# A change to a kernel

A Trainium2 kernel in Tile for eight cores. Each change is traced through the code before it is run; then its result is given, and at the end why.

## The reference

~~~python
import jax, jax.numpy as jnp
from jax import lax
import numpy as np
D_MODEL = 1024
BATCH = 1
SEQ = 512
DEPTH = 1
N_META = 16
D_RNN = 1024
N_RNN_HEADS = 4
RNN_HEAD_DIM = D_RNN // N_RNN_HEADS
RNN_CONV_WIDTH = 4
RG_LRU_C = 8.0
D_CONV = 1024
CONV_WIDTH = 31
D_FF = 2816
FFN_RESIDUAL_WEIGHT = 0.5
EPS = 1e-6
IN_SIZES = (D_RNN, D_RNN, D_CONV, D_CONV, D_MODEL, D_MODEL)
IN_TOTAL = sum(IN_SIZES)
IN_SPLITS = tuple(int(v) for v in np.cumsum(IN_SIZES)[:-1])
kernel_name = "hybrid_rglru_conformer_macaron"
def rmsnorm(x, g):
    xf = x.astype(jnp.float32)
    y = xf * lax.rsqrt(jnp.mean(xf * xf, axis=-1, keepdims=True) + EPS)
    return (y * g.astype(jnp.float32)).astype(x.dtype)
def layernorm(x, g, b):
    xf = x.astype(jnp.float32)
    mu = jnp.mean(xf, axis=-1, keepdims=True)
    var = jnp.mean(jnp.square(xf - mu), axis=-1, keepdims=True)
    y = (xf - mu) * lax.rsqrt(var + EPS)
    return (y * g.astype(jnp.float32) + b.astype(jnp.float32)).astype(x.dtype)
def swiglu_ffn(h, w_gu, w_down):
    gate, up = jnp.split(h @ w_gu, 2, axis=-1)
    return (jax.nn.silu(gate) * up) @ w_down
def causal_depthwise_conv(x, w, b):
    k_width, channels = w.shape
    out = lax.conv_general_dilated(
        x, w[:, None, :].astype(x.dtype), window_strides=(1,), padding=((k_width - 1, 0),),
        dimension_numbers=("NWC", "WIO", "NWC"), feature_group_count=channels)
    return out + b
def rg_lru(x, w_a, b_a, w_x, b_x, lam):
    bsz, t_len, _ = x.shape
    xb = x.reshape(bsz, t_len, N_RNN_HEADS, RNN_HEAD_DIM)
    r = jax.nn.sigmoid((jnp.einsum("bthi,hij->bthj", xb, w_a).reshape(bsz, t_len, D_RNN) + b_a).astype(jnp.float32))
    i = jax.nn.sigmoid((jnp.einsum("bthi,hij->bthj", xb, w_x).reshape(bsz, t_len, D_RNN) + b_x).astype(jnp.float32))
    log_a = -RG_LRU_C * r * jax.nn.softplus(-lam.astype(jnp.float32))
    a = jnp.exp(log_a)
    u = jnp.sqrt(-jnp.expm1(2.0 * log_a)) * (i * x.astype(jnp.float32))
    def combine(left, right):
        a_l, h_l = left
        a_r, h_r = right
        return a_l * a_r, a_r * h_l + h_r
    _, h = lax.associative_scan(combine, (a, u), axis=1)
    return h.astype(x.dtype)
def token_mixer(h, w_in, b_in, rnn_conv_w, rnn_conv_b, rg_w_a, rg_b_a, rg_w_x, rg_b_x, rg_lambda,
                rnn_w_proj, conv_dw_w, conv_dw_b, conv_ln_g, conv_ln_b, conv_w_proj, conv_b_proj, w_out):
    proj = h @ w_in + b_in
    x_rnn, y_rnn, glu_v, glu_g, gate_a, gate_b = jnp.split(proj, IN_SPLITS, axis=-1)
    xr = causal_depthwise_conv(x_rnn, rnn_conv_w, rnn_conv_b)
    xr = rg_lru(xr, rg_w_a, rg_b_a, rg_w_x, rg_b_x, rg_lambda)
    y_a = (xr * jax.nn.gelu(y_rnn)) @ rnn_w_proj
    v = glu_v * jax.nn.sigmoid(glu_g)
    v = causal_depthwise_conv(v, conv_dw_w, conv_dw_b)
    v = jax.nn.silu(layernorm(v, conv_ln_g, conv_ln_b))
    y_b = v @ conv_w_proj + conv_b_proj
    merged = jax.nn.sigmoid(gate_a) * y_a + jax.nn.sigmoid(gate_b) * y_b
    return merged @ w_out
def setup_float32(seed: int = 0) -> dict:
    key = jax.random.key(0)
    ks = iter(jax.random.split(key, 40))
    L = DEPTH
    f32 = jnp.float32
    def nrm(shape, fan_in):
        return jax.random.normal(next(ks), shape, f32) * (fan_in ** -0.5)
    def gain(shape):
        return 1.0 + 0.02 * jax.random.normal(next(ks), shape, f32)
    def bias(shape):
        return 0.01 * jax.random.normal(next(ks), shape, f32)
    x = jax.random.normal(next(ks), (BATCH, SEQ, D_MODEL), f32)
    meta_tokens = jax.random.normal(next(ks), (N_META, D_MODEL), f32)
    u = jax.random.uniform(next(ks), (L, D_RNN), f32, minval=0.9, maxval=0.999)
    s = u ** (1.0 / RG_LRU_C)
    rg_lambda = jnp.log(s) - jnp.log1p(-s)
    return {
        "x": x,
        "meta_tokens": meta_tokens,
        "ffn1_norm": gain((L, D_MODEL)),
        "ffn1_w_gu": nrm((L, D_MODEL, 2 * D_FF), D_MODEL),
        "ffn1_w_down": nrm((L, D_FF, D_MODEL), D_FF),
        "mix_norm": gain((L, D_MODEL)),
        "w_in": nrm((L, D_MODEL, IN_TOTAL), D_MODEL),
        "b_in": bias((L, IN_TOTAL)),
        "rnn_conv_w": nrm((L, RNN_CONV_WIDTH, D_RNN), RNN_CONV_WIDTH),
        "rnn_conv_b": bias((L, D_RNN)),
        "rg_w_a": nrm((L, N_RNN_HEADS, RNN_HEAD_DIM, RNN_HEAD_DIM), RNN_HEAD_DIM),
        "rg_b_a": bias((L, D_RNN)),
        "rg_w_x": nrm((L, N_RNN_HEADS, RNN_HEAD_DIM, RNN_HEAD_DIM), RNN_HEAD_DIM),
        "rg_b_x": bias((L, D_RNN)),
        "rg_lambda": rg_lambda,
        "rnn_w_proj": nrm((L, D_RNN, D_MODEL), D_RNN),
        "conv_dw_w": nrm((L, CONV_WIDTH, D_CONV), CONV_WIDTH),
        "conv_dw_b": bias((L, D_CONV)),
        "conv_ln_g": gain((L, D_CONV)),
        "conv_ln_b": bias((L, D_CONV)),
        "conv_w_proj": nrm((L, D_CONV, D_MODEL), D_CONV),
        "conv_b_proj": bias((L, D_MODEL)),
        "w_out": nrm((L, D_MODEL, D_MODEL), D_MODEL),
        "ffn2_norm": gain((L, D_MODEL)),
        "ffn2_w_gu": nrm((L, D_MODEL, 2 * D_FF), D_MODEL),
        "ffn2_w_down": nrm((L, D_FF, D_MODEL), D_FF),
        "final_norm": gain((D_MODEL,)),
    }
def reference_float32(x, meta_tokens, ffn1_norm, ffn1_w_gu, ffn1_w_down, mix_norm, w_in, b_in,
              rnn_conv_w, rnn_conv_b, rg_w_a, rg_b_a, rg_w_x, rg_b_x, rg_lambda, rnn_w_proj,
              conv_dw_w, conv_dw_b, conv_ln_g, conv_ln_b, conv_w_proj, conv_b_proj, w_out,
              ffn2_norm, ffn2_w_gu, ffn2_w_down, final_norm):
    bsz = x.shape[0]
    meta = jnp.broadcast_to(meta_tokens.astype(x.dtype)[None], (bsz, N_META, x.shape[-1]))
    h = jnp.concatenate([meta, x], axis=1)
    for l in range(DEPTH):
        h = h + FFN_RESIDUAL_WEIGHT * swiglu_ffn(rmsnorm(h, ffn1_norm[l]), ffn1_w_gu[l], ffn1_w_down[l])
        h = h + token_mixer(rmsnorm(h, mix_norm[l]), w_in[l], b_in[l], rnn_conv_w[l], rnn_conv_b[l],
                            rg_w_a[l], rg_b_a[l], rg_w_x[l], rg_b_x[l], rg_lambda[l], rnn_w_proj[l],
                            conv_dw_w[l], conv_dw_b[l], conv_ln_g[l], conv_ln_b[l], conv_w_proj[l],
                            conv_b_proj[l], w_out[l])
        h = h + FFN_RESIDUAL_WEIGHT * swiglu_ffn(rmsnorm(h, ffn2_norm[l]), ffn2_w_gu[l], ffn2_w_down[l])
    return rmsnorm(h, final_norm)[:, N_META:, :]
_drawn_inputs = setup_float32
def setup_float32(seed=0):
    import zlib
    import numpy as np
    out = dict(_drawn_inputs(seed))
    spreads = {}
    factors = {'ffn1_norm': 6.797,
     'mix_norm': 6.013,
     'b_in': 10.436,
     'rnn_conv_b': 13.279,
     'rg_b_a': 64.0,
     'rg_b_x': 53.579,
     'conv_dw_b': 64.0,
     'conv_ln_g': 64.0,
     'conv_ln_b': 200.0,
     'conv_b_proj': 200.0,
     'ffn2_norm': 22.102,
     'final_norm': 21.979}
    for name, (base, spread) in spreads.items():
        noise = np.random.default_rng([zlib.crc32(name.encode()), seed]).standard_normal(out[name].shape)
        drawn = base * np.exp(spread * noise) if base else spread * noise
        out[name] = __import__('jax').numpy.asarray(drawn.astype(out[name].dtype))
    for name, factor in factors.items():
        out[name] = (out[name] * factor).astype(out[name].dtype)
    return out
def setup_inputs():
    return {k: jnp.asarray(v).astype(jnp.bfloat16) for k, v in setup_float32(0).items()}
def reference(**inputs):
    out = reference_float32(**{k: v.astype(jnp.float32) for k, v in inputs.items()})
    return jax.tree.map(lambda v: v.astype(jnp.bfloat16), out)
~~~

## The kernel

This version passes the check below.

~~~python
import concourse.bass as bass
from concourse import mybir
BF = mybir.dt.bfloat16
F32 = mybir.dt.float32
I32 = mybir.dt.int32
A = mybir.AluOpType
F = mybir.ActivationFunctionType
ALL = ("core_a", "core_b", "hbm")
HEAD = ("core_a", "core_b")
G8 = [list(range(8))]
EPS = 1e-6
P = 128
NB = 33
TH = 8 * NB
FF = 352
MS = [(0, 128), (128, 128), (256, 96)]
(V_G1, V_GM, V_LG, V_LB, V_CBP, V_G2, V_GF) = (0, 8, 16, 24, 32, 40, 48)
V_BX, V_B = 56, 58
V_RCB, V_RCW, V_DWB, V_BA, V_BI, V_LAM, V_DW = 63, 65, 73, 74, 75, 76, 77
NV = 108
def input_shard_spec():
    return {
        "ffn1_w_down": (None, ALL, None),
        "ffn2_w_down": (None, ALL, None),
        "rnn_conv_w": (None, None, HEAD),
        "rnn_conv_b": (None, HEAD),
        "rg_w_a": (None, HEAD, None, "hbm"),
        "rg_w_x": (None, HEAD, None, "hbm"),
        "rg_b_a": (None, ALL),
        "rg_b_x": (None, ALL),
        "rg_lambda": (None, ALL),
        "conv_dw_w": (None, None, ALL),
        "conv_dw_b": (None, ALL),
    }
def kernel(tc, ins, outs):
    nc = tc.nc
    out = outs[0]
    spid = nc.sync.partition_id()
    apid = nc.scalar.partition_id()
    vpid = nc.vector.partition_id()
    with tc.sbuf_pool(name="w", bufs=1) as wp, tc.sbuf_pool(name="s", bufs=1) as sp, tc.sbuf_pool(
        name="t", bufs=2
    ) as tp, tc.sbuf_pool(name="b", bufs=2) as bp, tc.sbuf_pool(name="u", bufs=1) as up, tc.psum_pool(name="mm", bufs=5) as mmp, tc.psum_pool(name="sm", bufs=2) as smp, tc.psum_pool(
        name="st", bufs=1
    ) as stp:
        def mm_tile(name="mm", dt=F32, n=512):
            return mmp.tile([P, n], dt, name=name, tag="mm")
        x, meta = ins["x"], ins["meta_tokens"]
        xt = [[sp.tile([88, 1024], BF, name=f"x{h}{i}") for i in range(3)] for h in range(2)]
        rows = sp.tile([P, P], BF, name="rows")
        nc.gpsimd.memset(rows[:], 0.0)
        def load_x(h):
            for i in range(3):
                t0 = h * TH + i * 88 - 16
                if t0 < 0:
                    nc.sync.dma_start(out=xt[h][i][0:16, :], in_=meta[:, :])
                    nc.sync.dma_start(out=xt[h][i][16:88, :], in_=x[0, 0:72, :])
                else:
                    nc.sync.dma_start(out=xt[h][i][:], in_=x[0, t0 : t0 + 88, :])
        load_x(0)
        def vrow(r, src, n):
            nc.scalar.dma_start(out=rows[r : r + n, :], in_=src)
        def v8(name):
            a = ins[name]
            a = a[0, :] if len(a.shape) == 2 else a[:]
            return a.rearrange("(c p) -> c p", p=P)
        vrow(V_G1, v8("ffn1_norm"), 8)
        b_in = ins["b_in"][0, :]
        vrow(V_BX, b_in[bass.ds((apid // 2) * 256, 256)].rearrange("(c p) -> c p", p=P), 2)
        vrow(V_B, b_in.rearrange("(s n) -> s n", s=6)[1:6, bass.ds(apid * 128, 128)], 5)
        vrow(V_GM, v8("mix_norm"), 8)
        vrow(V_LG, v8("conv_ln_g"), 8)
        vrow(V_LB, v8("conv_ln_b"), 8)
        vrow(V_CBP, v8("conv_b_proj"), 8)
        vrow(V_G2, v8("ffn2_norm"), 8)
        vrow(V_GF, v8("final_norm"), 8)
        vrow(V_RCB, v8("rnn_conv_b"), 2)
        vrow(V_RCW, ins["rnn_conv_w"][0].rearrange("k (c p) -> (k c) p", p=P), 8)
        vrow(V_DWB, ins["conv_dw_b"][:, :], 1)
        vrow(V_BA, ins["rg_b_a"][:, :], 1)
        vrow(V_BI, ins["rg_b_x"][:, :], 1)
        vrow(V_LAM, ins["rg_lambda"][:, :], 1)
        vrow(V_DW, ins["conv_dw_w"][0], 31)
        def load_w(name, src, k, n, tag=None):
            t = wp.tile([P, k, n], BF, name=name, tag=tag or name)
            nc.sync.dma_start(out=t[:], in_=src.rearrange("(k p) n -> p k n", p=P))
            return t
        def load_ffn(pre):
            w = ins[pre + "_w_gu"][0]
            wg = load_w(pre + "g", w[:, bass.ds(spid * FF, FF)], 8, FF, "fg")
            wu = load_w(pre + "u", w[:, bass.ds(spid * FF + 2816, FF)], 8, FF, "fu")
            wd = wp.tile([P, 3, 1024], BF, name=pre + "d", tag="fd")
            def down():
                d = ins[pre + "_w_down"][0]
                nc.sync.dma_start(out=wd[:, 0:2, :], in_=d[0:256, :].rearrange("(k p) n -> p k n", p=P))
                nc.sync.dma_start(out=wd[0:96, 2, :], in_=d[256:352, :])
            return wg, wu, wd, down
        wg1, wu1, wd1, down1 = load_ffn("ffn1")
        load_x(1)
        down1()
        w_in = ins["w_in"][0]
        def wcol(name, s):
            return load_w(name, w_in[:, bass.ds(spid * 128 + s * 1024, 128)], 8, 128)
        win_g = wcol("win_g", 3)
        win_v = wcol("win_v", 2)
        win_x = load_w("win_x", w_in[:, bass.ds((spid // 2) * 256, 256)], 8, 256)
        rga = load_w("rga", ins["rg_w_a"][0, 0], 2, 128)
        rgx = load_w("rgx", ins["rg_w_x"][0, 0], 2, 128)
        win_y = wcol("win_y", 1)
        win_ga = wcol("win_ga", 4)
        win_gb = wcol("win_gb", 5)
        cbrow = wp.tile([1, 1024], BF, name="cbrow")
        nc.sync.dma_start(out=cbrow[:], in_=ins["conv_b_proj"][:, :])
        wpa = load_w("wpa", ins["rnn_w_proj"][0], 8, 1024)
        wpb = load_w("wpb", ins["conv_w_proj"][0], 8, 1024)
        wo = load_w("wo", ins["w_out"][0], 8, 1024)
        ones = wp.tile([P, P], BF, name="ones")
        nc.vector.memset(ones[:], 1.0)
        ident = wp.tile([P, P], BF, name="ident")
        nc.gpsimd.affine_select(
            ident[:], ones[:], pattern=[[-1, P]], compare_op=A.is_equal, fill=0.0, base=0, channel_multiplier=1
        )
        onesw = up.tile([88, 3, TH], BF, name="onesw")
        nc.vector.memset(onesw[:], 1.0)
        esel = up.tile([88, 3, TH], BF, name="esel")
        nc.gpsimd.affine_select(
            esel[:], onesw[:], pattern=[[88, 3], [-1, TH]], compare_op=A.is_equal, fill=0.0, base=0, channel_multiplier=1
        )
        sel = wp.tile([88, 3, NB], BF, name="sel")
        nc.vector.tensor_copy(sel[:], esel[:, :, bass.ds(vpid * NB, NB)])
        vps = mm_tile("vps", BF, 1024)
        nc.tensor.transpose(vps[:, 0:P], rows[:], ident[:])
        vec = wp.tile([P, P], F32, name="vec")
        nc.vector.tensor_copy(vec[:], vps[:, 0:P])
        def col(i):
            return vec[:, i : i + 1]
        def cb(i, n):
            return vec[:, i : i + 8].unsqueeze(2).broadcast_to([P, 8, n])
        def rsqrt(x_, shape, tag):
            p, n = shape
            xi = x_.bitcast(I32)
            yi = tp.tile([p, n], I32, name="rs_y", tag=tag + "y")
            xh = tp.tile([p, n], F32, name="rs_xh", tag=tag + "xh")
            t = tp.tile([p, n], F32, name="rs_t", tag=tag + "t")
            nc.vector.tensor_scalar(yi[:], xi, 1, None, op0=A.logical_shift_right)
            nc.vector.tensor_scalar(yi[:], yi[:], -1.0, 1597463007.0, op0=A.mult, op1=A.add)
            nc.vector.tensor_scalar(xh[:], x_, -0.5, None, op0=A.mult)
            y = yi[:].bitcast(F32)
            for _ in range(3):
                nc.vector.tensor_tensor(t[:], y, y, op=A.mult)
                nc.vector.tensor_tensor(t[:], t[:], xh[:], op=A.mult)
                nc.vector.scalar_tensor_tensor(out=y, in0=t[:], scalar=1.5, in1=y, op0=A.add, op1=A.mult)
            return y
        xn = [None, None]
        def prep(h):
            ssq = tp.tile([88, 3], F32, name="ssq")
            junk = up.tile([88, 1024], BF, name="junk")
            for i in range(3):
                nc.scalar.activation(junk[:], xt[h][i][:], F.Square, accum_out=ssq[:, i : i + 1])
            ms = tp.tile([88, 3], F32, name="ms")
            nc.vector.tensor_scalar(ms[:], ssq[:], 1.0 / 1024, EPS, op0=A.mult, op1=A.add)
            rstd = rsqrt(ms[:], (88, 3), "r0")
            xT = bp.tile([P, 8, TH], BF, name=f"xT{h}", tag="xT")
            for i in range(3):
                xs = tp.tile([88, 1024], BF, name="xs", tag="xs")
                nc.vector.tensor_scalar(xs[:], xt[h][i][:], rstd[:, i : i + 1], None, op0=A.mult)
                ps = mm_tile("tps", BF, 1024)
                for c in range(8):
                    nc.tensor.transpose(ps[:, c * 88 : (c + 1) * 88], xs[:, c * P : (c + 1) * P], ident[0:88, 0:88])
                nc.vector.tensor_tensor(
                    xT[:, :, i * 88 : (i + 1) * 88],
                    ps[:, 0 : 8 * 88].rearrange("p (c t) -> p c t", c=8),
                    cb(V_G1, 88),
                    op=A.mult,
                )
            xn[h] = xT
        def ffn(h, rhs, wg, wu, wd, tag):
            at = sp.tile([P, 3, TH], BF, name=f"at{tag}{h}")
            for m, (o, n) in enumerate(MS):
                pg = mm_tile("pg")
                pu = mm_tile("pu")
                for k in range(8):
                    nc.tensor.matmul(pg[0:n, 0:TH], wg[:, k, o : o + n], rhs(k), start=k == 0, stop=k == 7)
                sg = tp.tile([P, TH], BF, name="sg")
                nc.scalar.activation(sg[0:n, :], pg[0:n, 0:TH], F.Silu)
                for k in range(8):
                    nc.tensor.matmul(pu[0:n, 0:TH], wu[:, k, o : o + n], rhs(k), start=k == 0, stop=k == 7)
                nc.vector.tensor_tensor(at[0:n, m, :], pu[0:n, 0:TH], sg[0:n, :], op=A.mult)
            dst = bp.tile([P, 8, 8, NB], BF, name=f"dst{tag}{h}", tag="dst")
            for c in range(8):
                pd = mm_tile("pd")
                for m, (o, n) in enumerate(MS):
                    nc.tensor.matmul(
                        pd[:, 0:TH], wd[0:n, m, c * P : (c + 1) * P], at[0:n, m, :], start=m == 0, stop=m == 2
                    )
                src = pd[:, 0:TH].rearrange("p (s t) -> p s t", s=8)
                if c % 2 == 0:
                    nc.scalar.activation(dst[:, :, c, :], src, F.Copy, scale=0.5)
                else:
                    nc.vector.tensor_scalar(dst[:, :, c, :], src, 0.5, None, op0=A.mult)
            rcv = bp.tile([P, 8, TH], BF, name=f"rcv{tag}{h}", tag="rcv")
            a2a(rcv[:], dst[:].rearrange("p s c t -> p s (c t)"), h)
            return rcv
        def a2a(dst, src, h):
            with tc.collective(replica_groups=G8, shared_outs=[dst], sems=1, stream=f"s{h}") as cc:
                inc = cc.remote_dma_broadcast_einops(dst, src, remote_sem=cc.sems[0], rearrange="R p S f -> S p R f")
                cc.wait_inc(cc.sems[0], inc, acquire=[dst])
        def ag(dst, src, h, pat="R p f -> S p R f"):
            with tc.collective(replica_groups=G8, shared_outs=[dst], sems=1, stream=f"s{h}") as cc:
                inc = cc.remote_dma_broadcast_einops(dst, src, remote_sem=cc.sems[0], repeat=pat)
                cc.wait_inc(cc.sems[0], inc, acquire=[dst])
        def norm(ps, gi, name, h, res=True):
            sq = tp.tile([P, TH], BF, name="sq")
            nc.scalar.activation(sq[:], ps, F.Square)
            hg = tp.tile([P, 8, NB], F32, name="hg")
            nc.vector.tensor_tensor(hg[:], ps.rearrange("p (c t) -> p c t", c=8), cb(gi, NB), op=A.mult)
            st = stp.tile([P, 512], F32, name="st", tag="st")
            for c in range(8):
                nc.tensor.matmul(
                    st[:, 0:NB], ones[:], sq[:, c * NB : (c + 1) * NB], start=c == 0, stop=c == 7
                )
            ms = tp.tile([P, NB], F32, name="nms")
            nc.vector.tensor_scalar(ms[:], st[:, 0:NB], 1.0 / 1024, EPS, op0=A.mult, op1=A.add)
            y = rsqrt(ms[:], (P, NB), "rn")
            hn = sp.tile([P, TH], BF, name=f"{name}{h}")
            nc.vector.tensor_tensor(
                hn[:].rearrange("p (c t) -> p c t", c=8), hg[:], y.unsqueeze(1).broadcast_to([P, 8, NB]), op=A.mult
            )
            hr = None
            if res:
                hr = sp.tile([P, TH], BF, name=f"{name}r{h}")
                nc.scalar.copy(hr[:], ps)
            return hn, hr
        hres = [None, None]
        hall = [None, None]
        def post1(h, rcv):
            ps = smp.tile([P, 512], F32, name="sum", tag="sm")
            for r in range(8):
                nc.tensor.matmul(ps[:, 0:TH], ident[:], rcv[:, r, :], start=r == 0, stop=False)
            for c in range(8):
                for i in range(3):
                    nc.tensor.matmul(
                        ps[:, c * NB : (c + 1) * NB],
                        xt[h][i][:, c * P : (c + 1) * P],
                        sel[:, i, :],
                        start=False,
                        stop=c == 7 and i == 2,
                    )
            hn, hres[h] = norm(ps[:, 0:TH], V_GM, "h1", h)
            ha = bp.tile([P, 8, TH], BF, name=f"ha1{h}", tag="ha")
            ag(ha[:], hn[:], h)
            hall[h] = ha
        def rhs_of(ha):
            v = ha[:].rearrange("p r (c t) -> p r c t", c=8)
            return lambda k: v[:, :, k, :]
        vbuf = sp.tile([P, 30 + 2 * TH], BF, name="vbuf")
        xbuf = sp.tile([P, 2, 3 + 2 * TH], BF, name="xbuf")
        nc.gpsimd.memset(vbuf[:, 0:30], 0.0)
        nc.gpsimd.memset(xbuf[:, :, 0:3], 0.0)
        hs = sp.tile([P, 2 * TH], F32, name="hs")
        dconv = wp.tile([P, 31, P], BF, name="dconv")
        dcx = wp.tile([P, 8, P], BF, name="dcx")
        sc4 = wp.tile([P, 8], F32, name="sc4")
        def consts2():
            for k in range(8):
                nc.vector.tensor_scalar(dcx[:, k, :], ident[:], col(V_RCW + k), None, op0=A.mult)
            for k in range(31):
                nc.vector.tensor_scalar(dconv[:, k, :], ident[:], col(V_DW + k), None, op0=A.mult)
            l = col(V_LAM)
            nc.scalar.activation(sc4[:, 4:5], l, F.Abs)
            nc.scalar.activation(sc4[:, 4:5], sc4[:, 4:5], F.Exp, scale=-1.0)
            nc.scalar.activation(sc4[:, 4:5], sc4[:, 4:5], F.Ln, bias=1.0)
            nc.vector.tensor_scalar(sc4[:, 5:6], l, -1.0, 0.0, op0=A.mult, op1=A.max)
            nc.vector.tensor_tensor(sc4[:, 6:7], sc4[:, 4:5], sc4[:, 5:6], op=A.add)
            nc.vector.tensor_scalar(sc4[:, 0:1], sc4[:, 6:7], 4.0, None, op0=A.mult)
            nc.vector.tensor_scalar(sc4[:, 1:2], sc4[:, 6:7], -4.0, None, op0=A.mult)
            nc.vector.tensor_scalar(sc4[:, 2:3], col(V_BA), 0.5, None, op0=A.mult)
            nc.vector.tensor_scalar(sc4[:, 3:4], col(V_BI), 0.5, None, op0=A.mult)
        hb = wp.tile([P, 8], F32, name="hb")
        def consts3():
            nc.vector.tensor_scalar(hb[:, 0:5], vec[:, V_B : V_B + 5], 0.5, None, op0=A.mult)
        def proj(h, w, cols, rhs):
            ps = mm_tile("win")
            for k in range(8):
                nc.tensor.matmul(
                    ps[:, 0:TH].rearrange("p (r t) -> p r t", r=8), w[:, k, cols], rhs(k), start=k == 0, stop=k == 7
                )
            return ps[:, 0:TH]
        full = slice(0, 128)
        rcv2 = [None, None]
        def sig_from_tanh(dst, t):
            nc.vector.tensor_scalar(dst, t, 0.5, 0.5, op0=A.mult, op1=A.add)
        def mixer(h):
            rhs = rhs_of(hall[h])
            o = h * TH
            dst = sp.tile([P, 8, 4, NB], BF, name=f"dm{h}")
            pg = proj(h, win_g, full, rhs)
            tg = tp.tile([P, TH], BF, name="tg")
            nc.scalar.activation(tg[:], pg, F.Tanh, scale=0.5, bias=hb[:, 2:3])
            sig_from_tanh(tg[:], tg[:])
            pv = proj(h, win_v, full, rhs)
            nc.vector.scalar_tensor_tensor(
                out=vbuf[:, 30 + o : 30 + o + TH], in0=pv, scalar=col(V_B + 1), in1=tg[:], op0=A.add, op1=A.mult
            )
            for j in range(2):
                px = proj(h, win_x, slice(j * 128, j * 128 + 128), rhs)
                nc.scalar.activation(xbuf[:, j, 3 + o : 3 + o + TH], px, F.Identity, bias=col(V_BX + j))
            pc = mm_tile("pc")
            for k in range(31):
                nc.tensor.matmul(pc[:, 0:TH], dconv[:, k, :], vbuf[:, o + k : o + k + TH], start=k == 0, stop=k == 30)
            nc.vector.tensor_scalar(
                dst[:, :, 0, :], pc[:, 0:TH].rearrange("p (s t) -> p s t", s=8), col(V_DWB), None, op0=A.add
            )
            xr = tp.tile([P, 2, TH], BF, name="xr")
            for j in range(2):
                px = mm_tile("pxc")
                for k in range(4):
                    nc.tensor.matmul(
                        px[:, 0:TH], dcx[:, 2 * k + j, :], xbuf[:, j, o + k : o + k + TH], start=k == 0, stop=k == 3
                    )
                nc.vector.tensor_scalar(xr[:, j, :], px[:, 0:TH], col(V_RCB + j), None, op0=A.add)
            pr = mm_tile("pr")
            pi = mm_tile("pi")
            for j in range(2):
                nc.tensor.matmul(pr[:, 0:TH], rga[:, j, :], xr[:, j, :], start=j == 0, stop=j == 1)
            for j in range(2):
                nc.tensor.matmul(pi[:, 0:TH], rgx[:, j, :], xr[:, j, :], start=j == 0, stop=j == 1)
            tr = up.tile([P, TH], F32, name="tr")
            nc.scalar.activation(tr[:], pr[:, 0:TH], F.Tanh, scale=0.5, bias=sc4[:, 2:3])
            ti = up.tile([P, TH], F32, name="ti")
            nc.scalar.activation(ti[:], pi[:, 0:TH], F.Tanh, scale=0.5, bias=sc4[:, 3:4])
            th = up.tile([P, TH], F32, name="th")
            nc.scalar.activation(th[:], tr[:], F.Tanh, scale=sc4[:, 0:1], bias=sc4[:, 0:1])
            aa = up.tile([P, TH], F32, name="aa")
            nc.scalar.activation(aa[:], tr[:], F.Exp, scale=sc4[:, 1:2], bias=sc4[:, 1:2])
            a2 = up.tile([P, TH], F32, name="a2")
            nc.scalar.activation(a2[:], aa[:], F.Square)
            nc.vector.scalar_tensor_tensor(out=a2[:], in0=a2[:], scalar=1.0, in1=th[:], op0=A.add, op1=A.mult)
            nc.scalar.activation(a2[:], a2[:], F.Sqrt, scale=0.25)
            ix = up.tile([P, TH], F32, name="ix")
            nc.vector.scalar_tensor_tensor(
                out=ix[:],
                in0=ti[:],
                scalar=1.0,
                in1=xr[:].rearrange("p j t -> p (j t)")[:, bass.ds((vpid % 2) * TH, TH)],
                op0=A.add,
                op1=A.mult,
            )
            nc.vector.tensor_tensor(ix[:], ix[:], a2[:], op=A.mult)
            nc.vector.tensor_tensor_scan(
                out=hs[:, o : o + TH],
                data0=aa[:],
                data1=ix[:],
                initial=0.0 if h == 0 else hs[:, o - 1 : o],
                op0=A.mult,
                op1=A.add,
            )
            py = proj(h, win_y, full, rhs)
            yg = up.tile([P, TH], F32, name="yg")
            nc.scalar.activation(yg[:], py, F.Gelu_apprx_tanh, bias=col(V_B + 0))
            nc.vector.tensor_tensor(
                dst[:, :, 1, :],
                hs[:, o : o + TH].rearrange("p (s t) -> p s t", s=8),
                yg[:].rearrange("p (s t) -> p s t", s=8),
                op=A.mult,
            )
            for q, w in ((0, win_ga), (1, win_gb)):
                pga = proj(h, w, full, rhs)
                tt = tp.tile([P, TH], BF, name="tt")
                nc.scalar.activation(tt[:], pga, F.Tanh, scale=0.5, bias=hb[:, 3 + q : 4 + q])
                sig_from_tanh(dst[:, :, 2 + q, :], tt[:].rearrange("p (s t) -> p s t", s=8))
            r2 = sp.tile([P, 8, 4 * NB], BF, name=f"r2{h}")
            a2a(r2[:], dst[:].rearrange("p s q t -> p s (q t)"), h)
            rcv2[h] = r2
        onesrow = wp.tile([1, NB], BF, name="onesrow")
        nc.vector.memset(onesrow[:], 1.0)
        def tail(h):
            r2 = rcv2[h][:].rearrange("p r (q t) -> p r q t", q=4)
            cv, za, ga, gb = (r2[:, :, q, :] for q in range(4))
            st = stp.tile([P, 512], F32, name="st", tag="st")
            for c in range(8):
                nc.tensor.matmul(st[:, 0:NB], ones[:], cv[:, c, :], start=c == 0, stop=c == 7)
            mean = tp.tile([P, NB], F32, name="mean")
            nc.vector.tensor_scalar(mean[:], st[:, 0:NB], 1.0 / 1024, None, op0=A.mult)
            cen = up.tile([P, 8, NB], F32, name="cen")
            nc.vector.tensor_tensor(cen[:], cv, mean[:].unsqueeze(1).broadcast_to([P, 8, NB]), op=A.subtract)
            sq = tp.tile([P, TH], BF, name="sq2")
            nc.scalar.activation(sq[:], cen[:].rearrange("p c t -> p (c t)"), F.Square)
            st2 = stp.tile([P, 512], F32, name="st2", tag="st")
            for c in range(8):
                nc.tensor.matmul(
                    st2[:, 0:NB], ones[:], sq[:, c * NB : (c + 1) * NB], start=c == 0, stop=c == 7
                )
            nc.vector.tensor_tensor(cen[:], cen[:], cb(V_LG, NB), op=A.mult)
            ms = tp.tile([P, NB], F32, name="lms")
            nc.vector.tensor_scalar(ms[:], st2[:, 0:NB], 1.0 / 1024, EPS, op0=A.mult, op1=A.add)
            y = rsqrt(ms[:], (P, NB), "rl")
            nc.vector.tensor_tensor(cen[:], cen[:], y.unsqueeze(1).broadcast_to([P, 8, NB]), op=A.mult)
            nc.vector.tensor_tensor(cen[:], cen[:], cb(V_LB, NB), op=A.add)
            zb = tp.tile([P, 8, NB], BF, name="zb")
            nc.scalar.activation(zb[:], cen[:], F.Silu)
            pa = smp.tile([P, 512], F32, name="pa", tag="sm")
            for c in range(8):
                for r in range(8):
                    nc.tensor.matmul(
                        pa[:, c * NB : (c + 1) * NB],
                        wpa[:, r, c * P : (c + 1) * P],
                        za[:, r, :],
                        start=r == 0,
                        stop=r == 7,
                    )
            pb = smp.tile([P, 512], F32, name="pb", tag="sm")
            for c in range(8):
                nc.tensor.matmul(
                    pb[:, c * NB : (c + 1) * NB], cbrow[:, c * P : (c + 1) * P], onesrow[:], start=True, stop=False
                )
                for r in range(8):
                    nc.tensor.matmul(
                        pb[:, c * NB : (c + 1) * NB],
                        wpb[:, r, c * P : (c + 1) * P],
                        zb[:, r, :],
                        start=False,
                        stop=r == 7,
                    )
            m1 = up.tile([P, 8, NB], F32, name="m1")
            nc.vector.tensor_tensor(m1[:], pa[:, 0:TH].rearrange("p (c t) -> p c t", c=8), ga, op=A.mult)
            m2 = up.tile([P, 8, NB], F32, name="m2")
            nc.vector.tensor_tensor(m2[:], pb[:, 0:TH].rearrange("p (c t) -> p c t", c=8), gb, op=A.mult)
            mg = tp.tile([P, 8, NB], BF, name="mg")
            nc.vector.tensor_tensor(mg[:], m1[:], m2[:], op=A.add)
            po = smp.tile([P, 512], F32, name="po", tag="sm")
            nc.tensor.matmul(po[:, 0:TH], ident[:], hres[h][:], start=True, stop=False)
            for c in range(8):
                for r in range(8):
                    nc.tensor.matmul(
                        po[:, c * NB : (c + 1) * NB],
                        wo[:, r, c * P : (c + 1) * P],
                        mg[:, r, :],
                        start=False,
                        stop=c == 7 and r == 7,
                    )
            hn, hres[h] = norm(po[:, 0:TH], V_G2, "h2", h)
            ha = bp.tile([P, 8, TH], BF, name=f"ha2{h}", tag="ha")
            ag(ha[:], hn[:], h)
            hall[h] = ha
        def final(h, rcv):
            ps = smp.tile([P, 512], F32, name="fsum", tag="sm")
            nc.tensor.matmul(ps[:, 0:TH], ident[:], hres[h][:], start=True, stop=False)
            for r in range(8):
                nc.tensor.matmul(ps[:, 0:TH], ident[:], rcv[:, r, :], start=False, stop=r == 7)
            hn, _ = norm(ps[:, 0:TH], V_GF, "h3", h, res=False)
            ha = bp.tile([P, 8, 8, NB], BF, name=f"ha3{h}", tag="ha")
            ag(ha[:], hn[:].rearrange("p (c t) -> p c t", c=8), h, "R p c t -> S p c R t")
            hv = ha[:].rearrange("p c r t -> p c (r t)")
            for i in range(3):
                n = 88
                pt = mm_tile("ptr", BF, 1024)
                for c in range(8):
                    nc.tensor.transpose(pt[0:n, c * P : (c + 1) * P], hv[:, c, i * n : (i + 1) * n], ident[:])
                o = tp.tile([P, 1024], BF, name="o", tag="xs")
                nc.vector.tensor_copy(o[0:n, 0:512], pt[0:n, 0:512])
                nc.scalar.copy(o[0:n, 512:1024], pt[0:n, 512:1024])
                t0 = h * TH + i * n - 16
                lo = max(0, -t0)
                nc.sync.dma_start(out=out[0, t0 + lo : t0 + n, :], in_=o[lo:n, :])
        prep(0)
        prep(1)
        rc = [None, None]
        for h in range(2):
            rc[h] = ffn(h, lambda k, h=h: xn[h][:, k, :], wg1, wu1, wd1, "a")
            if h == 0:
                consts3()
                consts2()
        wg2, wu2, wd2, down2 = load_ffn("ffn2")
        down2()
        for h in range(2):
            post1(h, rc[h])
            mixer(h)
        for h in range(2):
            tail(h)
            rc[h] = ffn(h, lambda k, f=rhs_of(hall[h]): f(k), wg2, wu2, wd2, "b")
        for h in range(2):
            final(h, rc[h])
~~~

## The check

Each version is built for the chip and then run in the instruction-level simulator with its race detector on. The run must end, and the outputs must be finite and agree with the reference within bounds. A version can fail by a data race, a semaphore race, a deadlock, NaN or inf, wrong values, a read of memory that it has not written, or a refusal by the build. The simulator fills memory that was never written with NaN and refuses most reads of bytes that still belong to an earlier tile. Tile gives a tile its slot at its first write; tiles of one tag take their slots in the order in which the code first writes them, while other ready work may be reordered; a deadlock over slots is found when the kernel is built.

## Change 1, to the kernel above

~~~diff
--- before.py
+++ after.py
@@ -14,10 +14,10 @@
 TH = 8 * NB
 FF = 352
 MS = [(0, 128), (128, 128), (256, 96)]
-(V_G1, V_GM, V_LG, V_LB, V_CBP, V_G2, V_GF) = (0, 8, 16, 24, 32, 40, 48)
-V_BX, V_B = 56, 58
-V_RCB, V_RCW, V_DWB, V_BA, V_BI, V_LAM, V_DW = 63, 65, 73, 74, 75, 76, 77
-NV = 108
+(V_GM, V_LG, V_LB, V_G2, V_GF) = (0, 8, 16, 24, 32)
+V_BX, V_B = 40, 42
+V_RCB, V_RCW, V_DWB, V_BA, V_BI, V_DW = 47, 49, 57, 58, 59, 60
+NV = 91
 def input_shard_spec():
     return {
         "ffn1_w_down": (None, ALL, None),
@@ -36,7 +36,7 @@
     nc = tc.nc
     out = outs[0]
     spid = nc.sync.partition_id()
-    apid = nc.scalar.partition_id()
+    gpid = nc.gpsimd.partition_id()
     vpid = nc.vector.partition_id()
     with tc.sbuf_pool(name="w", bufs=1) as wp, tc.sbuf_pool(name="s", bufs=1) as sp, tc.sbuf_pool(
         name="t", bufs=2
@@ -46,64 +46,75 @@
         def mm_tile(name="mm", dt=F32, n=512):
             return mmp.tile([P, n], dt, name=name, tag="mm")
         x, meta = ins["x"], ins["meta_tokens"]
-        xt = [[sp.tile([88, 1024], BF, name=f"x{h}{i}") for i in range(3)] for h in range(2)]
+        xall = [sp.tile([88, 3, 1024], BF, name=f"x{h}") for h in range(2)]
+        xt = [[xall[h][:, i, :] for i in range(3)] for h in range(2)]
         rows = sp.tile([P, P], BF, name="rows")
-        nc.gpsimd.memset(rows[:], 0.0)
-        def load_x(h):
-            for i in range(3):
-                t0 = h * TH + i * 88 - 16
-                if t0 < 0:
-                    nc.sync.dma_start(out=xt[h][i][0:16, :], in_=meta[:, :])
-                    nc.sync.dma_start(out=xt[h][i][16:88, :], in_=x[0, 0:72, :])
-                else:
-                    nc.sync.dma_start(out=xt[h][i][:], in_=x[0, t0 : t0 + 88, :])
-        load_x(0)
-        def vrow(r, src, n):
-            nc.scalar.dma_start(out=rows[r : r + n, :], in_=src)
+        rows1 = sp.tile([8, P], BF, name="rows1")
+        lamc = wp.tile([P, 1], BF, name="lamc")
         def v8(name):
             a = ins[name]
             a = a[0, :] if len(a.shape) == 2 else a[:]
             return a.rearrange("(c p) -> c p", p=P)
-        vrow(V_G1, v8("ffn1_norm"), 8)
+        nc.sync.dma_start(out=xall[0][16:88, 0, :], in_=x[0, 0:72, :])
+        nc.scalar.dma_start(out=xall[0][0:16, 0, :], in_=meta[:, :])
+        nc.sync.dma_start(out=xall[0][:, 1, :], in_=x[0, 72:160, :])
+        nc.scalar.dma_start(out=rows1[:], in_=v8("ffn1_norm"))
+        nc.sync.dma_start(out=xall[0][:, 2, :], in_=x[0, 160:248, :])
+        nc.scalar.dma_start(out=lamc[:], in_=ins["rg_lambda"].rearrange("o p -> p o"))
+        def vrow(r, src, n):
+            nc.gpsimd.dma_start(out=rows[r : r + n, :], in_=src)
         b_in = ins["b_in"][0, :]
-        vrow(V_BX, b_in[bass.ds((apid // 2) * 256, 256)].rearrange("(c p) -> c p", p=P), 2)
-        vrow(V_B, b_in.rearrange("(s n) -> s n", s=6)[1:6, bass.ds(apid * 128, 128)], 5)
         vrow(V_GM, v8("mix_norm"), 8)
-        vrow(V_LG, v8("conv_ln_g"), 8)
-        vrow(V_LB, v8("conv_ln_b"), 8)
-        vrow(V_CBP, v8("conv_b_proj"), 8)
-        vrow(V_G2, v8("ffn2_norm"), 8)
-        vrow(V_GF, v8("final_norm"), 8)
+        vrow(V_BX, b_in[bass.ds((gpid // 2) * 256, 256)].rearrange("(c p) -> c p", p=P), 2)
+        vrow(V_B, b_in.rearrange("(s n) -> s n", s=6)[1:6, bass.ds(gpid * 128, 128)], 5)
         vrow(V_RCB, v8("rnn_conv_b"), 2)
         vrow(V_RCW, ins["rnn_conv_w"][0].rearrange("k (c p) -> (k c) p", p=P), 8)
         vrow(V_DWB, ins["conv_dw_b"][:, :], 1)
         vrow(V_BA, ins["rg_b_a"][:, :], 1)
         vrow(V_BI, ins["rg_b_x"][:, :], 1)
-        vrow(V_LAM, ins["rg_lambda"][:, :], 1)
         vrow(V_DW, ins["conv_dw_w"][0], 31)
-        def load_w(name, src, k, n, tag=None):
+        vrow(V_LG, v8("conv_ln_g"), 8)
+        vrow(V_LB, v8("conv_ln_b"), 8)
+        vrow(V_G2, v8("ffn2_norm"), 8)
+        vrow(V_GF, v8("final_norm"), 8)
+        recent = []
+        def paced(inst, n):
+            if n and len(recent) >= n:
+                tc.add_manual_dep(
+                    inst.ins,
+                    recent[-n].ins.name,
+                    mybir.DependencyInfo(mybir.DependencyClass.Sync, mybir.DependencyReason.DATA),
+                    reason="pace",
+                )
+            recent.append(inst)
+        def load_w(name, src, k, n, tag=None, parts=1, pace=0):
             t = wp.tile([P, k, n], BF, name=name, tag=tag or name)
-            nc.sync.dma_start(out=t[:], in_=src.rearrange("(k p) n -> p k n", p=P))
+            v = src.rearrange("(k p) n -> p k n", p=P)
+            kk = k // parts
+            for q in range(parts):
+                d = nc.sync.dma_start(out=t[:, q * kk : (q + 1) * kk, :], in_=v[:, q * kk : (q + 1) * kk, :])
+                paced(d, pace)
             return t
-        def load_ffn(pre):
+        def load_ffn(pre, parts=1, pace=0):
             w = ins[pre + "_w_gu"][0]
-            wg = load_w(pre + "g", w[:, bass.ds(spid * FF, FF)], 8, FF, "fg")
-            wu = load_w(pre + "u", w[:, bass.ds(spid * FF + 2816, FF)], 8, FF, "fu")
+            wg = load_w(pre + "g", w[:, bass.ds(spid * FF, FF)], 8, FF, "fg", parts, pace)
+            wu = load_w(pre + "u", w[:, bass.ds(spid * FF + 2816, FF)], 8, FF, "fu", parts, pace)
             wd = wp.tile([P, 3, 1024], BF, name=pre + "d", tag="fd")
             def down():
                 d = ins[pre + "_w_down"][0]
-                nc.sync.dma_start(out=wd[:, 0:2, :], in_=d[0:256, :].rearrange("(k p) n -> p k n", p=P))
-                nc.sync.dma_start(out=wd[0:96, 2, :], in_=d[256:352, :])
+                for q in range(3):
+                    n = (128, 128, 96)[q]
+                    paced(nc.sync.dma_start(out=wd[0:n, q, :], in_=d[128 * q : 128 * q + n, :]), pace)
             return wg, wu, wd, down
-        wg1, wu1, wd1, down1 = load_ffn("ffn1")
-        load_x(1)
+        wg1, wu1, wd1, down1 = load_ffn("ffn1", 2)
+        nc.sync.dma_start(out=xall[1][:], in_=x[0, 248:512, :].rearrange("(i p) d -> p i d", p=88))
         down1()
         w_in = ins["w_in"][0]
         def wcol(name, s):
             return load_w(name, w_in[:, bass.ds(spid * 128 + s * 1024, 128)], 8, 128)
+        win_x = load_w("win_x", w_in[:, bass.ds((spid // 2) * 256, 256)], 8, 256)
         win_g = wcol("win_g", 3)
         win_v = wcol("win_v", 2)
-        win_x = load_w("win_x", w_in[:, bass.ds((spid // 2) * 256, 256)], 8, 256)
         rga = load_w("rga", ins["rg_w_a"][0, 0], 2, 128)
         rgx = load_w("rgx", ins["rg_w_x"][0, 0], 2, 128)
         win_y = wcol("win_y", 1)
@@ -111,9 +122,9 @@
         win_gb = wcol("win_gb", 5)
         cbrow = wp.tile([1, 1024], BF, name="cbrow")
         nc.sync.dma_start(out=cbrow[:], in_=ins["conv_b_proj"][:, :])
-        wpa = load_w("wpa", ins["rnn_w_proj"][0], 8, 1024)
-        wpb = load_w("wpb", ins["conv_w_proj"][0], 8, 1024)
-        wo = load_w("wo", ins["w_out"][0], 8, 1024)
+        wpb = load_w("wpb", ins["conv_w_proj"][0], 8, 1024, None, 8, 3)
+        wpa = load_w("wpa", ins["rnn_w_proj"][0], 8, 1024, None, 8, 3)
+        wo = load_w("wo", ins["w_out"][0], 8, 1024, None, 8, 3)
         ones = wp.tile([P, P], BF, name="ones")
         nc.vector.memset(ones[:], 1.0)
         ident = wp.tile([P, P], BF, name="ident")
@@ -128,13 +139,28 @@
         )
         sel = wp.tile([88, 3, NB], BF, name="sel")
         nc.vector.tensor_copy(sel[:], esel[:, :, bass.ds(vpid * NB, NB)])
-        vps = mm_tile("vps", BF, 1024)
-        nc.tensor.transpose(vps[:, 0:P], rows[:], ident[:])
-        vec = wp.tile([P, P], F32, name="vec")
-        nc.vector.tensor_copy(vec[:], vps[:, 0:P])
+        sc4 = wp.tile([P, 8], F32, name="sc4")
+        nc.scalar.preload_act_table_set("natural_log_exp_and_others")
+        nc.scalar.activation(sc4[:, 4:5], lamc[:], F.Abs)
+        nc.scalar.activation(sc4[:, 4:5], sc4[:, 4:5], F.Exp, scale=-1.0)
+        nc.scalar.activation(sc4[:, 4:5], sc4[:, 4:5], F.Ln, bias=1.0)
+        nc.vector.tensor_scalar(sc4[:, 5:6], lamc[:], -1.0, 0.0, op0=A.mult, op1=A.max)
+        nc.vector.tensor_tensor(sc4[:, 6:7], sc4[:, 4:5], sc4[:, 5:6], op=A.add)
+        nc.vector.tensor_scalar(sc4[:, 0:1], sc4[:, 6:7], 4.0, None, op0=A.mult)
+        nc.vector.tensor_scalar(sc4[:, 1:2], sc4[:, 6:7], -4.0, None, op0=A.mult)
+        nc.scalar.preload_act_table(F.Silu)
+        v1ps = mm_tile("v1ps", BF, 1024)
+        nc.tensor.transpose(v1ps[:, 0:8], rows1[:], ident[0:8, 0:8])
+        vec1 = wp.tile([P, 8], F32, name="vec1")
+        nc.vector.tensor_copy(vec1[:], v1ps[:, 0:8])
+        vec = wp.tile([P, NV], F32, name="vec")
+        def load_vec():
+            vps = mm_tile("vps", BF, 1024)
+            nc.tensor.transpose(vps[:, 0:NV], rows[0:NV, :], ident[0:NV, 0:NV])
+            nc.vector.tensor_copy(vec[:], vps[:, 0:NV])
         def col(i):
             return vec[:, i : i + 1]
-        def cb(i, n):
+        def cb(i, n, vec=vec):
             return vec[:, i : i + 8].unsqueeze(2).broadcast_to([P, 8, n])
         def rsqrt(x_, shape, tag):
             p, n = shape
@@ -146,7 +172,7 @@
             nc.vector.tensor_scalar(yi[:], yi[:], -1.0, 1597463007.0, op0=A.mult, op1=A.add)
             nc.vector.tensor_scalar(xh[:], x_, -0.5, None, op0=A.mult)
             y = yi[:].bitcast(F32)
-            for _ in range(3):
+            for _ in range(2):
                 nc.vector.tensor_tensor(t[:], y, y, op=A.mult)
                 nc.vector.tensor_tensor(t[:], t[:], xh[:], op=A.mult)
                 nc.vector.scalar_tensor_tensor(out=y, in0=t[:], scalar=1.5, in1=y, op0=A.add, op1=A.mult)
@@ -155,22 +181,34 @@
         def prep(h):
             ssq = tp.tile([88, 3], F32, name="ssq")
             junk = up.tile([88, 1024], BF, name="junk")
+            junkv = up.tile([88, 1024], BF, name="junkv")
             for i in range(3):
-                nc.scalar.activation(junk[:], xt[h][i][:], F.Square, accum_out=ssq[:, i : i + 1])
+                if i == 1:
+                    nc.vector.scalar_tensor_tensor(
+                        out=junkv[:],
+                        in0=xt[h][i],
+                        scalar=1.0,
+                        in1=xt[h][i],
+                        op0=A.mult,
+                        op1=A.mult,
+                        accum_out=ssq[:, i : i + 1],
+                    )
+                else:
+                    nc.scalar.activation(junk[:], xt[h][i], F.Square, accum_out=ssq[:, i : i + 1])
             ms = tp.tile([88, 3], F32, name="ms")
             nc.vector.tensor_scalar(ms[:], ssq[:], 1.0 / 1024, EPS, op0=A.mult, op1=A.add)
             rstd = rsqrt(ms[:], (88, 3), "r0")
             xT = bp.tile([P, 8, TH], BF, name=f"xT{h}", tag="xT")
             for i in range(3):
                 xs = tp.tile([88, 1024], BF, name="xs", tag="xs")
-                nc.vector.tensor_scalar(xs[:], xt[h][i][:], rstd[:, i : i + 1], None, op0=A.mult)
+                nc.vector.tensor_scalar(xs[:], xt[h][i], rstd[:, i : i + 1], None, op0=A.mult)
                 ps = mm_tile("tps", BF, 1024)
                 for c in range(8):
                     nc.tensor.transpose(ps[:, c * 88 : (c + 1) * 88], xs[:, c * P : (c + 1) * P], ident[0:88, 0:88])
                 nc.vector.tensor_tensor(
                     xT[:, :, i * 88 : (i + 1) * 88],
                     ps[:, 0 : 8 * 88].rearrange("p (c t) -> p c t", c=8),
-                    cb(V_G1, 88),
+                    cb(0, 88, vec1),
                     op=A.mult,
                 )
             xn[h] = xT
@@ -258,22 +296,21 @@
         nc.gpsimd.memset(vbuf[:, 0:30], 0.0)
         nc.gpsimd.memset(xbuf[:, :, 0:3], 0.0)
         hs = sp.tile([P, 2 * TH], F32, name="hs")
-        dconv = wp.tile([P, 31, P], BF, name="dconv")
+        id32 = wp.tile([P, 32], BF, name="id32")
+        dc = wp.tile([P, 31, 32], BF, name="dc")
         dcx = wp.tile([P, 8, P], BF, name="dcx")
-        sc4 = wp.tile([P, 8], F32, name="sc4")
         def consts2():
+            nc.gpsimd.tensor_tensor(id32[:], ident[:, 0:32], ident[:, 32:64], op=A.add)
+            nc.gpsimd.tensor_tensor(id32[:], id32[:], ident[:, 64:96], op=A.add)
+            nc.gpsimd.tensor_tensor(id32[:], id32[:], ident[:, 96:128], op=A.add)
             for k in range(8):
-                nc.vector.tensor_scalar(dcx[:, k, :], ident[:], col(V_RCW + k), None, op0=A.mult)
-            for k in range(31):
-                nc.vector.tensor_scalar(dconv[:, k, :], ident[:], col(V_DW + k), None, op0=A.mult)
-            l = col(V_LAM)
-            nc.scalar.activation(sc4[:, 4:5], l, F.Abs)
-            nc.scalar.activation(sc4[:, 4:5], sc4[:, 4:5], F.Exp, scale=-1.0)
-            nc.scalar.activation(sc4[:, 4:5], sc4[:, 4:5], F.Ln, bias=1.0)
-            nc.vector.tensor_scalar(sc4[:, 5:6], l, -1.0, 0.0, op0=A.mult, op1=A.max)
-            nc.vector.tensor_tensor(sc4[:, 6:7], sc4[:, 4:5], sc4[:, 5:6], op=A.add)
-            nc.vector.tensor_scalar(sc4[:, 0:1], sc4[:, 6:7], 4.0, None, op0=A.mult)
-            nc.vector.tensor_scalar(sc4[:, 1:2], sc4[:, 6:7], -4.0, None, op0=A.mult)
+                nc.gpsimd.tensor_scalar(dcx[:, k, :], ident[:], col(V_RCW + k), None, op0=A.mult)
+            nc.vector.tensor_tensor(
+                dc[:],
+                id32[:].unsqueeze(1).broadcast_to([P, 31, 32]),
+                vec[:, V_DW : V_DW + 31].unsqueeze(2).broadcast_to([P, 31, 32]),
+                op=A.mult,
+            )
             nc.vector.tensor_scalar(sc4[:, 2:3], col(V_BA), 0.5, None, op0=A.mult)
             nc.vector.tensor_scalar(sc4[:, 3:4], col(V_BI), 0.5, None, op0=A.mult)
         hb = wp.tile([P, 8], F32, name="hb")
@@ -293,23 +330,18 @@
         def mixer(h):
             rhs = rhs_of(hall[h])
             o = h * TH
-            dst = sp.tile([P, 8, 4, NB], BF, name=f"dm{h}")
+            dst = sp.tile([P, 8, 3, NB], BF, name=f"dm{h}")
+            dcv = sp.tile([P, 8, NB], BF, name=f"dcv{h}")
+            for j in range(2):
+                px = proj(h, win_x, slice(j * 128, j * 128 + 128), rhs)
+                nc.scalar.activation(xbuf[:, j, 3 + o : 3 + o + TH], px, F.Identity, bias=col(V_BX + j))
             pg = proj(h, win_g, full, rhs)
-            tg = tp.tile([P, TH], BF, name="tg")
+            tg = tp.tile([P, TH], F32, name="tg")
             nc.scalar.activation(tg[:], pg, F.Tanh, scale=0.5, bias=hb[:, 2:3])
             sig_from_tanh(tg[:], tg[:])
             pv = proj(h, win_v, full, rhs)
             nc.vector.scalar_tensor_tensor(
                 out=vbuf[:, 30 + o : 30 + o + TH], in0=pv, scalar=col(V_B + 1), in1=tg[:], op0=A.add, op1=A.mult
-            )
-            for j in range(2):
-                px = proj(h, win_x, slice(j * 128, j * 128 + 128), rhs)
-                nc.scalar.activation(xbuf[:, j, 3 + o : 3 + o + TH], px, F.Identity, bias=col(V_BX + j))
-            pc = mm_tile("pc")
-            for k in range(31):
-                nc.tensor.matmul(pc[:, 0:TH], dconv[:, k, :], vbuf[:, o + k : o + k + TH], start=k == 0, stop=k == 30)
-            nc.vector.tensor_scalar(
-                dst[:, :, 0, :], pc[:, 0:TH].rearrange("p (s t) -> p s t", s=8), col(V_DWB), None, op0=A.add
             )
             xr = tp.tile([P, 2, TH], BF, name="xr")
             for j in range(2):
@@ -355,11 +387,39 @@
                 op0=A.mult,
                 op1=A.add,
             )
+            pcs = [mm_tile(f"pc{i}") for i in range(4)]
+            for k in range(31):
+                j = k % 4
+                for i in range(4):
+                    nc.tensor.matmul(
+                        pcs[i][32 * j : 32 * j + 32, 0:TH],
+                        dc[32 * i : 32 * i + 32, k, :],
+                        vbuf[32 * i : 32 * i + 32, o + k : o + k + TH],
+                        start=k < 4,
+                        stop=k + 4 > 30,
+                        tile_position=(32 * i, 32 * j),
+                    )
+            ev = tp.tile([P, 4, TH], BF, name="ev")
+            for i in range(4):
+                if i % 2:
+                    nc.vector.tensor_copy(ev[:, i, :], pcs[i][:, 0:TH])
+                else:
+                    nc.scalar.copy(ev[:, i, :], pcs[i][:, 0:TH])
+            pcv = mm_tile("pcv")
+            for i in range(4):
+                nc.tensor.matmul(
+                    pcv[32 * i : 32 * i + 32, 0:TH], id32[:], ev[:, i, :], start=True, stop=True, tile_position=(0, 32 * i)
+                )
+            nc.vector.tensor_scalar(
+                dcv[:], pcv[:, 0:TH].rearrange("p (s t) -> p s t", s=8), col(V_DWB), None, op0=A.add
+            )
+            r2c = sp.tile([P, 8, NB], BF, name=f"r2c{h}")
+            a2a(r2c[:], dcv[:], h)
             py = proj(h, win_y, full, rhs)
             yg = up.tile([P, TH], F32, name="yg")
             nc.scalar.activation(yg[:], py, F.Gelu_apprx_tanh, bias=col(V_B + 0))
             nc.vector.tensor_tensor(
-                dst[:, :, 1, :],
+                dst[:, :, 0, :],
                 hs[:, o : o + TH].rearrange("p (s t) -> p s t", s=8),
                 yg[:].rearrange("p (s t) -> p s t", s=8),
                 op=A.mult,
@@ -368,15 +428,16 @@
                 pga = proj(h, w, full, rhs)
                 tt = tp.tile([P, TH], BF, name="tt")
                 nc.scalar.activation(tt[:], pga, F.Tanh, scale=0.5, bias=hb[:, 3 + q : 4 + q])
-                sig_from_tanh(dst[:, :, 2 + q, :], tt[:].rearrange("p (s t) -> p s t", s=8))
-            r2 = sp.tile([P, 8, 4 * NB], BF, name=f"r2{h}")
+                sig_from_tanh(dst[:, :, 1 + q, :], tt[:].rearrange("p (s t) -> p s t", s=8))
+            r2 = sp.tile([P, 8, 3 * NB], BF, name=f"r2{h}")
             a2a(r2[:], dst[:].rearrange("p s q t -> p s (q t)"), h)
-            rcv2[h] = r2
+            rcv2[h] = (r2, r2c)
         onesrow = wp.tile([1, NB], BF, name="onesrow")
         nc.vector.memset(onesrow[:], 1.0)
         def tail(h):
-            r2 = rcv2[h][:].rearrange("p r (q t) -> p r q t", q=4)
-            cv, za, ga, gb = (r2[:, :, q, :] for q in range(4))
+            r2 = rcv2[h][0][:].rearrange("p r (q t) -> p r q t", q=3)
+            za, ga, gb = (r2[:, :, q, :] for q in range(3))
+            cv = rcv2[h][1]
             st = stp.tile([P, 512], F32, name="st", tag="st")
             for c in range(8):
                 nc.tensor.matmul(st[:, 0:NB], ones[:], cv[:, c, :], start=c == 0, stop=c == 7)
@@ -469,9 +530,10 @@
         for h in range(2):
             rc[h] = ffn(h, lambda k, h=h: xn[h][:, k, :], wg1, wu1, wd1, "a")
             if h == 0:
+                load_vec()
                 consts3()
                 consts2()
-        wg2, wu2, wd2, down2 = load_ffn("ffn2")
+        wg2, wu2, wd2, down2 = load_ffn("ffn2", 4, 3)
         down2()
         for h in range(2):
             post1(h, rc[h])
~~~

### Trace

1. Hunks in order.
 - Constants: row map of `rows` repacked, `NV = 91`.
 - `apid` becomes `gpid` on gpsimd.
 - `xall` replaces the six x tiles; memset of `rows` gone; `rows1` and `lamc` are new; small rows load from gpsimd.
 - `paced` adds dependencies between weight DMAs; weights load in parts.
 - The softplus chain reads `lamc`; table preloads are added; `vec1` and `load_vec` replace the early `vec`.
 - rsqrt runs two Newton steps.
 - `prep` squares chunk 1 on vector.
 - `dconv` becomes `id32` and `dc`; `dcx` moves to gpsimd.
 - `mixer`: win_x first, `tg` in F32, conv as 32x32 tiles in four PSUM tiles, `ev`, `pcv`, and a separate exchange `dcv` to `r2c`.
 - `tail` takes `cv` from `r2c`.

2. Is any row of `rows[0:NV, :]` unwritten now that the memset is gone? GM covers 0-7, LG 8-15, LB 16-23, G2 24-31, GF 32-39, BX 40-41, B 42-46, RCB 47-48, RCW 49-56, DWB 57, BA 58, BI 59, DW 60-90. That is 91 rows without a gap, and the transpose reads exactly 0 to 90. G1 went to `rows1`, used by `cb(0, 88, vec1)`. CBP had no reader; the bias comes through `cbrow`.

3. The transpose of 91 rows writes an odd count of bf16 elements. The Trainium skill's PSUM page says a 2-byte transpose writes pairs and zeroes the half-word after an odd last element. That is column 91; the copy takes `vps[:, 0:NV]`, so columns 0 to 90 only. The pairs start at word 0 and are aligned, so each value lands at its own place.

4. When is `vec` first read? `load_vec()` runs after `ffn(0)` and before `consts3()` and `consts2()`. `post1` reads `cb(V_GM)` later still. The default `vec=vec` binds after `vec = wp.tile(...)`. `prep` reads only `vec1`, written just above.

5. x rows: h=0 takes meta into partitions 0-15 and x 0:72 into 16-88, then 72:160 and 160:248. h=1 takes 248:512, 264 rows, as three blocks of 88 through `(i p) d -> p i d`. The old starts were 248, 336, 424, the same. `xt[h][i]` is now a slice [88, 1024], so `post1`'s column indexing still holds.

6. `lamc` is [128, 1] from a [1, 128] shard: 128 two-byte runs. Slow, but the destination partition is dim 0. `sc4` columns: 4 then 5, 6, 0, 1 here; 2 and 3 in `consts2`. Column 7 is never read.

7. `paced`: can it form a cycle? With n=3, the dependency goes to `recent[-3]`, an instruction already issued. The first paced one, wpb part 0, points at the DMA three entries back (`win_y`), since `cbrow` is not appended; the last wo part points at wo part 4. ffn2 parts wait for older wo or ffn2 parts and for the `fg`, `fu`, `fd` slots, freed by ffn1 matmuls that need none of those loads. Edges always point backwards in code, so no cycle.

8. The vector square in `prep`: in0 and in1 start at partition 0 of one slice, so no quadrant mismatch. The product goes to `junkv`, the sum to an F32 column. Whether `accum_out` adds when `op1` is mult is not printed; the Trainium skill does not say for this builder call. It is left as a residual risk.

9. rsqrt with two steps: the initial relative error near 3.4e-2 becomes about 1.8e-3, then about 5e-6. bf16 rounding dwarfs it.

10. Conv tiles. `id32[p, m]` is 1 where p mod 32 equals m, from the four column blocks of `ident`. `dc[p,k,m]` is `id32[p,m]` times weight k of channel p. For k=0, i=0: rows 0-31 of `dc` and of `vbuf` columns o to o+264, into `pcs[0][0:32]`. k=15, i=2: j=3, partitions 64-95 into `pcs[2][96:128]`, accumulating. k=30: j=2. Starts occur at k=0..3, one per quadrant; stops at k=27..30, with j=3,0,1,2. Taps are partitioned over j, 8+8+8+7 = 31.

11. Does one `start` clear another group? Four groups share a bank, but in different quadrants. The PSUM page limits the cleared zone to the bank times the written quadrants, so the open groups are independent.

12. Do two row tiles meet in one bank? Row tile i writes only `pcs[i]`, and each is its own bank-sized tile. Within one bank only column tiles differ, which that page allows. Tile positions (32i, 32j) match operand starts 32i and output starts 32j.

13. `ev` reads all 128 partitions of each `pcs[i]`; all four quadrants were written. `pcv[32i+m]` sums `ev[32j+m, i]` over j through `id32`, giving channel 32i+m. Its four matmuls share row position 0 and differ in quadrant. Rounding four partials to bf16 adds error comparable to that of the result's own bf16 store; `tg` in F32 removes one rounding elsewhere.

14. Slots of "mm": `pcs` takes four, `pcv` the fifth. `pr` and `pi` are emptied by the tanh reads, which need nothing from the conv. `py` follows and takes the slots of `pcs`, freed by the `ev` copies. 5+2+1 banks remain 8.

15. gpsimd operands are `ident`, `id32`, `vec`, `dcx`, all SBUF. No PSUM access there.

16. Exchange: `dcv` [P,8,33] into `r2c` [P,8,33] matches the pattern "R p S f". `dst` has three quantities: indices 0, 1, 2 in `mixer` and za, ga, gb in `tail` with q=3. Both exchanges use stream s{h} in one code order on all cores; `r2c0` and `r2c1` have their own slots, and each has its acquire.

17. `cv = rcv2[h][1]` is a tile, and `nc.vector.tensor_tensor(cen[:], cv, ...)` receives it without `[:]`. Shape [P,8,33] is right. Whether the builder takes a bare tile is not shown by the printed lines; no rule shown refuses it.

18. Space: the old sum per partition is about 201,040 bytes. Changes: `dconv` to `dc` and `id32` about -5,900, `ev` +4,224, `tg` +1,056, `junkv` +2,048, others small. The sum is near 202,600 against about 212,992, so it fits even with padding.

19. Weighing: no certain fault appears. Residual doubts are the bare `cv` operand, `accum_out` and the preload calls, all builder matters. The riskiest new access is the four-row-tile conv into PSUM, closed by `pcs[i][32 * j : 32 * j + 32, 0:TH]`, with one bank per row tile. The forecast is a pass.

Verdict before the run: it passes the check (chance of passing: 80 in 100).

### Result

The version passed the check.

## Why change 1 passed

A near version produced NaN or inf:

~~~text
concourse.bass_interp.WorkerFailure: Worker process crashed during simulation: 1 (exit code 1), 2 (exit code 1), 3 (exit code 1), 4 (exit code 1), 5 (exit code 1), 6 (exit code 1), 7 (exit code 1), 8 (exit code 1)
Worker 1 raised bass_rust.NonfiniteError: vps_465 has 1024 nan elements, 8.080808080808081%
(The other workers' errors are in this exception's `raised`, and on stderr.)
~~~

From that version to this one:

~~~diff
--- before.py
+++ after.py
@@ -16,7 +16,7 @@
 MS = [(0, 128), (128, 128), (256, 96)]
 (V_GM, V_LG, V_LB, V_G2, V_GF) = (0, 8, 16, 24, 32)
-V_BX, V_B = 48, 50
-V_RCB, V_RCW, V_DWB, V_BA, V_BI, V_DW = 55, 57, 65, 66, 67, 68
-NV = 99
+V_BX, V_B = 40, 42
+V_RCB, V_RCW, V_DWB, V_BA, V_BI, V_DW = 47, 49, 57, 58, 59, 60
+NV = 91
 def input_shard_spec():
     return {
~~~

The place most easily broken is the new parameter table. The change drops `nc.gpsimd.memset(rows[:], 0.0)` and the `V_CBP` rows, so every row that the transpose reads must now come from a DMA. The line that keeps it right is `V_BX, V_B = 40, 42` with the packed map after it and `NV = 91`. `V_GF` at 32 fills rows 32-39, BX starts at 40, and the last block, `vrow(V_DW, ins["conv_dw_w"][0], 31)`, ends at row 90. `rows[0:NV, :]` reads 0 to 90, all written.

The near version had `V_BX` at 48 and `NV = 99`. Nothing wrote rows 40-47, yet its transpose read 99 rows. The message gives 1024 NaN elements in `vps_465`: 8 unwritten rows become 8 columns on 128 partitions, 8 × 128 = 1024, and 1024 / (128 × 99) = 8.08%. In the original kernel the memset zeroed any unwritten row. The rule is the checker's: never-written memory holds NaN.

The split conv also holds. Its four groups per bank lie in different quadrants, which the PSUM page of the Trainium skill makes independent for `start`. Within one `mixer` call each row tile writes its own `pcs[i]`, so there different row tiles never share a bank.

The trace in hindsight. Step 2 decided it: it counted 91 rows "without a gap", which is exactly what the near version lacks. Two details elsewhere are wrong, without effect on the verdict. Step 5 writes partitions "16-88" where the slice `16:88` means 16 to 87. Step 13 says that `tg` in F32 removes one rounding; it removes two, at the Tanh write and at the `sig_from_tanh` write. The byte sum of step 18 recounts to 201,040 before and 202,622 after. Steps 8 and 17 left builder behaviour open: `accum_out` with `op1=A.mult`, and the bare tile `cv` as an operand. The pass settles both for the build and the simulator, and likewise the preload calls that step 19 left in doubt. Nothing here was run on a chip.

To carry over. When a change removes the memset of a staging tile and repacks its row map, list every row range written and check that together they cover exactly what the transpose reads, with no hole where a dropped entry stood.
